# A change to a kernel

A Trainium2 kernel in Tile. Each change is traced through the code before it is run; then its result is given, and at the end why.

## The inputs

From the reference program:

~~~python
D_MODEL = 1024
BATCH = 1
SEQ = 1024
DEPTH = 1
PLE_DIM = 256
N_HEADS = 8
N_KV = 2
HPG = N_HEADS // N_KV
HEAD_DIM = 64
ROT_DIM = HEAD_DIM // 4
ROPE_THETA = 500000.0
CMP_BLOCK = 32
CMP_STRIDE = 16
CMP_HIDDEN = 128
SEL_BLOCK = 64
SEL_TOPK = 16
WINDOW = 512
Q_BLOCK = 128
CONV_CH = 512
CONV_WIDTH = 31
FFN_DIM = 2816
FFN_CONV_WIDTH = 3
EPS = 1e-6
NEG = -1e30
FORCED_SCORE = 1e6
ATT_W = N_HEADS * HEAD_DIM
KV_W = N_KV * HEAD_DIM
IN_COLS = ATT_W + 6 * KV_W + 3 * N_HEADS + 2 * CONV_CH + 2 * D_MODEL
kernel_name = "hybrid_nsa_conformer_convffn_block"
_first_inputs = setup_inputs
_narrow_inputs = setup_inputs
~~~

The reference program's inputs, by name, type and shape:

~~~text
x: float32 [1, 1024, 1024]
p: float32 [1, 1, 1024, 256]
positions: int32 [1, 1024]
norm_mix_g: float32 [1, 1024]
w_in: float32 [1, 1024, 4376]
pe_k: float32 [1, 32, 64]
pe_v: float32 [1, 32, 64]
cmp_k_w1: float32 [1, 2048, 128]
cmp_k_w2: float32 [1, 128, 64]
cmp_v_w1: float32 [1, 2048, 128]
cmp_v_w2: float32 [1, 128, 64]
conv_dw_w: float32 [1, 31, 1, 512]
conv_dw_b: float32 [1, 512]
conv_ln_g: float32 [1, 512]
conv_ln_b: float32 [1, 512]
w_a: float32 [1, 512, 1024]
w_b: float32 [1, 512, 1024]
w_o: float32 [1, 1024, 1024]
norm_ffn_g: float32 [1, 1024]
w_up: float32 [1, 1024, 5632]
ffn_dw_w: float32 [1, 3, 1, 5632]
ffn_dw_b: float32 [1, 5632]
w_down: float32 [1, 2816, 1024]
norm_ple_g: float32 [1, 1024]
w_ple_gate: float32 [1, 1024, 1024]
w_ple_proj: float32 [1, 256, 1024]
norm_final_g: float32 [1024]
~~~

## The kernel

This version passes the check below.

~~~python
from contextlib import ExitStack
import numpy as np
import concourse.bass as bass
import concourse.tile as tile
from concourse import mybir
from concourse._compat import with_exitstack
F32 = mybir.dt.float32
F32R = mybir.dt.float32r
BF16 = mybir.dt.bfloat16
I32 = mybir.dt.int32
AF = mybir.ActivationFunctionType
OP = mybir.AluOpType
AX = mybir.AxisListType
P = 128
T = 1024
D = 1024
KD = D // P
NCH = T // P
FFN = 2816
NF = FFN // P
CONV_CH = 512
CONV_W = 31
NEG = -1e30
EPS = 1e-6
N_CMP = 63
FG = 2
NGA = 4
C_Q, C_KC, C_VC, C_SEL, C_WIN, C_GLU, C_GA, C_GB = 0, 512, 640, 768, 1024, 1304, 2328, 3352
O_GMIX, O_GFFN, O_GPLE, O_GFIN = 0, 8, 16, 24
O_CW = 32
O_CB = O_CW + 4 * CONV_W
O_LG = O_CB + 4
O_LB = O_LG + 4
O_FW = O_LB + 4
O_FB = O_FW + 44 * 3
O_PEK = O_FB + 44
O_PEV = O_PEK + 16
N_PAR = O_PEV + 16
INV_FREQ = [500000.0 ** (-i / 16.0) for i in range(0, 16, 2)]
INV_FREQ = [float(np.float32(500000.0) ** (-np.float32(i) / np.float32(16))) for i in range(0, 16, 2)]
MAGIC = 12582912.0
TWO_PI = 2.0 * float(np.pi)
PI_1 = 6.28125
PI_2 = 2029.0 / 2.0 ** 20
PI_3 = TWO_PI - PI_1 - PI_2
@with_exitstack
def block_kernel(ctx, tc, xT, pT, pos, par_d, w_in, ck1, ck2, cv1, cv2, w_a, w_b, w_o, w_up, w_down,
                 w_pg, w_pp, outT):
    nc = tc.nc
    sb = ctx.enter_context(tc.tile_pool(name="sb", bufs=1))
    dr = ctx.enter_context(tc.tile_pool(name="dr", bufs=1, space=bass.MemoryType.DRAM))
    BUFS = {"sums": 3, "nm": 4, "rr": 3, "U": 16, "K": 4, "V": 4, "PS": 4, "PW": 4, "Q": 2, "PT": 2, "H": 4, "M": 4, "raw": 2, "wh": 2, "wl": 2}
    count = [0]
    def t(tag, shape, dt=F32):
        count[0] += 1
        return sb.tile(shape, dt, name=f"{tag}_{count[0]}", tag=tag, bufs=BUFS.get(tag, 1))
    PB = {}
    psum = [None, None]
    def psum_banks(**banks):
        if psum[0] is not None:
            psum[0].__exit__(None, None, None)
        psum[0] = tc.tile_pool(name="ps", bufs=1, space=bass.MemoryType.PSUM, reuse_waits="tile")
        psum[1] = psum[0].__enter__()
        PB.clear()
        PB.update(banks)
    def ps(tag, shape):
        count[0] += 1
        return psum[1].tile(shape, F32, name=f"ps{tag}_{count[0]}", tag="ps" + tag, bufs=PB[tag])
    psum_banks(A=2, PT=2, O=1, F=1)
    def f(ap):
        return ap.bitcast(F32)
    def split_w(raw, shape, hi_tag="wh", lo_tag="wl"):
        hi = t(hi_tag, shape, F32R)
        lo = t(lo_tag, shape, F32R)
        nc.scalar.activation(hi, raw, AF.Copy)
        nc.gpsimd.tensor_tensor(lo, raw, f(hi), op=OP.subtract)
        return hi, lo
    def load_w(src, shape, hi_tag="wh", lo_tag="wl", raw_tag="raw"):
        raw = t(raw_tag, shape)
        nc.sync.dma_start(raw, src)
        return split_w(raw, shape, hi_tag, lo_tag)
    def mm3(out, lh, ll, rh, rl, start, stop):
        nc.tensor.matmul(out, lh, rh, start=start, stop=False)
        nc.tensor.matmul(out, lh, rl, start=False, stop=False)
        nc.tensor.matmul(out, ll, rh, start=False, stop=stop)
    def wcols(w, c0, n, k0=0, k1=KD):
        return w[k0 * P:k1 * P, c0:c0 + n].rearrange("(k p) c -> p k c", p=P)
    par = sb.tile([P, N_PAR], F32, name="par")
    nc.sync.dma_start(par, par_d)
    ident = sb.tile([P, P], F32, name="ident")
    nc.gpsimd.memset(ident, 0.0)
    nc.gpsimd.affine_select(out=ident, in_=ident, pattern=[[-1, P]], compare_op=OP.not_equal, fill=1.0,
                            base=0, channel_multiplier=1)
    ones = sb.tile([P, 1], F32, name="ones")
    nc.vector.memset(ones, 1.0)
    Rs = sb.tile([P, T], F32, name="Rs")
    rT = sb.tile([P, NCH], F32, name="rT")
    rTs = sb.tile([P, NCH], F32, name="rTs")
    mhalf = sb.tile([P, NCH], F32, name="mhalf")
    nc.vector.memset(mhalf, -0.5)
    HALF = [slice(0, 512), slice(512, 1024)]
    def rstd(sq):
        pt = ps("F", [P, NCH])
        for c in range(NCH):
            nc.tensor.matmul(pt[:, c:c + 1], sq[c // 4][:, (c % 4) * P:(c % 4 + 1) * P], ones, start=True, stop=True)
        nc.vector.tensor_scalar(rT, pt, 1.0 / D, EPS, op0=OP.mult, op1=OP.add)
        nc.gpsimd.tensor_tensor(rT, rT, mhalf, op=OP.pow)
        for hf in range(2):
            pr = ps("PT", [P, 512])
            for c in range(4):
                cc = hf * 4 + c
                nc.tensor.matmul(pr[:, c * P:(c + 1) * P], rT[:, cc:cc + 1].to_broadcast([P, P]), ident,
                                 start=True, stop=True)
            nc.scalar.activation(Rs[:, HALF[hf]], pr, AF.Copy)
    def split_gain(j, src, goff, uh, ul):
        g = par[:, goff + j:goff + j + 1]
        nc.scalar.activation(uh, src, AF.Copy, scale=g)
        nc.vector.scalar_tensor_tensor(ul, src, g, f(uh), op0=OP.mult, op1=OP.subtract)
    def new_sq():
        return [t("PW", [P, 512]) for _ in range(2)]
    def add_sq(j, src, sq, eng):
        for hf in range(2):
            if j == 0:
                nc.scalar.activation(sq[hf], src[:, HALF[hf]], AF.Square)
            else:
                s = t("PW", [P, 512])
                nc.scalar.activation(s, src[:, HALF[hf]], AF.Square)
                eng.tensor_tensor(sq[hf], sq[hf], s, op=OP.add)
    uh = [t("U", [P, T], F32R) for _ in range(KD)]
    ul = [t("U", [P, T], F32R) for _ in range(KD)]
    sq = new_sq()
    xts = []
    w_first = load_w(wcols(w_in, C_GLU, P), [P, KD, P])
    for k in range(KD):
        xt = t("H" if k < 4 else "M", [P, T])
        nc.sync.dma_start(xt, xT[k * P:(k + 1) * P, :])
        split_gain(k, xt, O_GMIX, uh[k], ul[k])
        xts.append(xt)
    for k in range(KD):
        add_sq(k, xts[k], sq, nc.vector)
    rstd(sq)
    nc.vector.tensor_scalar(rTs, rT, 0.125, None, op0=OP.mult)
    rTh = sb.tile([P, NCH], F32, name="rTh")
    nc.vector.tensor_scalar(rTh, rT, 0.5, None, op0=OP.mult)
    scr = t("Q", [P, T])
    msk = sb.tile([P, 6, P], BF16, name="msk")
    nc.gpsimd.memset(scr, 0.0)
    nc.gpsimd.affine_select(out=scr[:, 0:P], in_=scr[:, 0:P], pattern=[[-1, P]], compare_op=OP.is_ge,
                            fill=NEG, base=0, channel_multiplier=1)
    nc.gpsimd.affine_select(out=scr[:, P:2 * P], in_=scr[:, P:2 * P], pattern=[[1, P]],
                            compare_op=OP.is_gt, fill=NEG, base=0, channel_multiplier=-1)
    cms = scr[:, 512:632]
    nc.gpsimd.affine_select(out=cms, in_=cms, pattern=[[-16, 120]], compare_op=OP.is_ge, fill=NEG,
                            base=16 * 56 - 31, channel_multiplier=1)
    nc.vector.memset(msk, 0.0)
    nc.vector.tensor_copy(msk[:, 5, :], scr[:, 0:P])
    nc.vector.tensor_copy(msk[:, 0, :], scr[:, P:2 * P])
    cmask = sb.tile([P, 120], BF16, name="cmask")
    nc.vector.tensor_copy(cmask, cms)
    valid = sb.tile([P, 1], F32, name="valid")
    nc.gpsimd.memset(valid, 1.0)
    nc.gpsimd.affine_select(out=valid, in_=valid, pattern=[[0, 1]], compare_op=OP.is_ge, fill=0.0,
                            base=-31, channel_multiplier=1)
    NP = NCH + 1
    posi = sb.tile([P, NP], I32, name="posi")
    nc.vector.memset(posi, 0)
    nc.sync.dma_start(posi[:, 0:NCH], bass.AP(tensor=pos.tensor, offset=pos.offset, ap=[[1, P], [P, NCH]]))
    nc.sync.dma_start(posi[0:N_CMP, NCH:NP],
                      bass.AP(tensor=pos.tensor, offset=pos.offset + 31, ap=[[16, N_CMP], [1, 1]]))
    posf = sb.tile([P, NP], F32, name="posf")
    nc.vector.tensor_copy(posf, posi)
    tg = t("PW", [P, 256])
    inv = tg[:, 0:8]
    for i in range(8):
        nc.vector.memset(inv[:, i:i + 1], INV_FREQ[i])
    cosT = sb.tile([P, NP, 8], F32, name="cosT")
    sinT = sb.tile([P, NP, 8], F32, name="sinT")
    ang = tg[:, 16:16 + NP * 8].rearrange("p (c i) -> p c i", i=8)
    kk = tg[:, 128:128 + NP * 8].rearrange("p (c i) -> p c i", i=8)
    nc.vector.tensor_tensor(ang, posf[:, :, None].to_broadcast([P, NP, 8]),
                            inv[:, None, :].to_broadcast([P, NP, 8]), op=OP.mult)
    nc.vector.tensor_scalar(kk, ang, 1.0 / TWO_PI, MAGIC, op0=OP.mult, op1=OP.add)
    nc.vector.tensor_scalar(kk, kk, -MAGIC, None, op0=OP.add)
    for cst in (PI_1, PI_2, PI_3):
        nc.vector.scalar_tensor_tensor(ang, kk, -cst, ang, op0=OP.mult, op1=OP.add)
    PIF = 3.1415925
    nc.vector.tensor_scalar(ang, ang, PIF, -PIF, op0=OP.min, op1=OP.max)
    nc.scalar.activation(sinT, ang, AF.Sin)
    nc.vector.tensor_scalar(ang, ang, TWO_PI / 4, None, op0=OP.add)
    nc.vector.tensor_scalar(kk, ang, PIF, -TWO_PI, op0=OP.is_gt, op1=OP.mult)
    nc.vector.tensor_tensor(ang, ang, kk, op=OP.add)
    nc.vector.tensor_scalar(ang, ang, PIF, -PIF, op0=OP.min, op1=OP.max)
    nc.scalar.activation(cosT, ang, AF.Sin)
    def rope(v, cos, sin, shape):
        n = int(np.prod(shape[1:]))
        tm = t("PW", [P, 4, 64])
        tm = [tm[:, i, :] for i in range(4)]
        def vw(a):
            a = a[:shape[0], :n]
            if len(shape) == 4:
                return a.rearrange("p (a b c) -> p a b c", b=shape[2], c=shape[3])
            if len(shape) == 3:
                return a.rearrange("p (a b) -> p a b", b=shape[2])
            return a
        tm = [vw(a) for a in tm]
        lo = (slice(None),) * (len(shape) - 1) + (slice(0, 8),)
        hi = (slice(None),) * (len(shape) - 1) + (slice(8, 16),)
        x1, x2 = v[lo], v[hi]
        e = nc.vector
        e.tensor_tensor(tm[0], x1, cos, op=OP.mult)
        e.tensor_tensor(tm[1], x2, sin, op=OP.mult)
        e.tensor_tensor(tm[2], x2, cos, op=OP.mult)
        e.tensor_tensor(tm[3], x1, sin, op=OP.mult)
        e.tensor_tensor(x1, tm[0], tm[1], op=OP.subtract)
        e.tensor_tensor(x2, tm[2], tm[3], op=OP.add)
    def z_tile(wh, wl, o=0):
        pz = ps("A", [P, T])
        for k in range(KD):
            for hf in range(2):
                s = slice(hf * 512, (hf + 1) * 512)
                mm3(pz[:, s], wh[:, k, o:o + P], wl[:, k, o:o + P], uh[k][:, s], ul[k][:, s],
                    k == 0, k == KD - 1)
        return pz
    pending = []
    def bg(n):
        for _ in range(min(n, len(pending))):
            pending.pop(0)()
    nc.vector.tensor_scalar(par[:, O_CW:O_CB], par[:, O_CW:O_CB], 0.5, None, op0=OP.mult)
    cw = par[:, O_CW:O_CB].rearrange("p (j k) -> p j k", k=CONV_W)
    acc = [None] * 4
    def conv_tap(j, y, tap):
        s = CONV_W - 1 - tap
        a = acc[j]
        w = cw[:, j, tap:tap + 1]
        if s == 0:
            nc.vector.tensor_scalar(a, y, w, par[:, O_CB + j:O_CB + j + 1], op0=OP.mult, op1=OP.add)
        else:
            nc.vector.scalar_tensor_tensor(a[:, s:], y[:, :T - s], w, a[:, s:], op0=OP.mult, op1=OP.add)
    def start_conv(j, y):
        acc[j] = t("H", [P, T])
        conv_tap(j, y, CONV_W - 1)
    for j in range(4):
        wa = w_first if j == 0 else load_w(wcols(w_in, C_GLU + j * P, P), [P, KD, P])
        pa = z_tile(*wa)
        ya = t("Q", [P, T])
        nc.vector.tensor_tensor(ya, pa, Rs, op=OP.mult)
        wb = load_w(wcols(w_in, C_GLU + 512 + j * P, P), [P, KD, P])
        pb = z_tile(*wb)
        yb = t("Q", [P, T])
        nc.vector.tensor_tensor(yb, pb, Rs, op=OP.mult)
        nc.scalar.activation(yb, yb, AF.Tanh, scale=0.5)
        y = t("PS", [P, T])
        nc.vector.scalar_tensor_tensor(y, yb, 1.0, ya, op0=OP.add, op1=OP.mult)
        pending.append(lambda j=j, y=y: start_conv(j, y))
        for tap in range(CONV_W - 2, -1, -1):
            pending.append(lambda j=j, y=y, tap=tap: conv_tap(j, y, tap))
    c_d = dr.tile([CONV_CH, T], F32, name="c_d")
    def ln_half(hf):
        nt = [t("PS", [P, 2, CONV_CH]) for _ in range(2)]
        st = []
        def one(c):
            n = nt[c // 2][:, c % 2, :]
            pt = ps("PT", [P, CONV_CH])
            for j in range(4):
                cc = hf * 4 + c
                nc.tensor.transpose(pt[:, j * P:(j + 1) * P], acc[j][:, cc * P:(cc + 1) * P], ident)
            nc.scalar.activation(n, pt, AF.Copy)
            s6 = t("s6", [P, 6])
            nc.vector.bn_stats(s6, n)
            mv = t("mv", [P, 2])
            nc.vector.bn_aggr(mv, s6)
            rs = t("lrs", [P, 1])
            nc.vector.tensor_scalar(rs, mv[:, 1:2], EPS, None, op0=OP.add)
            nc.gpsimd.tensor_tensor(rs, rs, mhalf[:, 0:1], op=OP.pow)
            nc.vector.tensor_scalar(n, n, mv[:, 0:1], rs, op0=OP.subtract, op1=OP.mult)
        def back(j):
            pt = ps("PT", [P, 512])
            for c in range(4):
                nc.tensor.transpose(pt[:, c * P:(c + 1) * P], nt[c // 2][:, c % 2, j * P:(j + 1) * P], ident)
            v = t("PW", [P, 512])
            nc.scalar.activation(v, pt, AF.Identity, scale=par[:, O_LG + j:O_LG + j + 1],
                                 bias=par[:, O_LB + j:O_LB + j + 1])
            th = t("PW", [P, 512])
            nc.scalar.activation(th, v, AF.Tanh, scale=0.5)
            nc.vector.scalar_tensor_tensor(v, th, 1.0, v, op0=OP.add, op1=OP.mult)
            nc.sync.dma_start(c_d[j * P:(j + 1) * P, hf * 512:(hf + 1) * 512], v)
        for c in range(4):
            pending.append(lambda c=c: one(c))
        for j in range(4):
            pending.append(lambda j=j: back(j))
    ln_half(0)
    ln_half(1)
    ga_d = dr.tile([D, T], F32, name="ga_d")
    gb_d = dr.tile([D, T], F32, name="gb_d")
    for j in range(NGA):
        pz = z_tile(*load_w(wcols(w_in, C_GA + j * P, P), [P, KD, P]))
        g_t = t("Q", [P, T])
        nc.vector.tensor_tensor(g_t, pz, Rs, op=OP.mult)
        nc.scalar.activation(g_t, g_t, AF.Tanh, scale=0.5)
        nc.sync.dma_start(ga_d[j * P:(j + 1) * P, :], g_t)
    kcmp = sb.tile([P, 2, 64], F32R, name="kcmp")
    vcmp = sb.tile([64, 2, P], F32R, name="vcmp")
    def compress(col0, w1, w2, ope, is_k):
        pz = z_tile(*load_w(wcols(w_in, col0, P), [P, KD, P]))
        zr = t("Q", [P, T])
        nc.vector.tensor_tensor(zr, pz, Rs, op=OP.mult)
        zv = zr.rearrange("p (m two) -> p two m", two=2)
        x32 = t("Q", [P, 2, 512])
        for pr in range(2):
            for g in range(2):
                nc.scalar.activation(x32[pr * 64:(pr + 1) * 64, g, :], zv[g * 64:(g + 1) * 64, pr, :], AF.Copy)
        xh, xl = split_w(x32, [P, 2, 512], "M", "M")
        w1v = w1.rearrange("(j p) h -> p j h", p=P)
        kt = t("K", [P, 1024])
        pacc = kt[:, 0:128]
        h1 = kt[:, 128:254].rearrange("p (n g) -> p n g", g=2)
        s = kt[:, 256:382].rearrange("p (n g) -> p n g", g=2)
        w2t = kt[:, 384:448]
        kv = kt[0:64, 512:640].rearrange("p (g d) -> p g d", d=64)
        kd = kt[0:64, 640:896].rearrange("p (g a d) -> p g a d", a=2, d=64)
        phid = ps("O", [P, N_CMP, 2])
        for h8 in range(2):
            raw = t("raw", [P, 8, P])
            nc.sync.dma_start(raw, w1v[:, h8 * 8:(h8 + 1) * 8, :])
            hi, lo = split_w(raw, [P, 8, P], "V", "V")
            prod = t("PT", [P, 8, P])
            pe = par[:, ope + h8 * 8:ope + h8 * 8 + 8]
            nc.gpsimd.tensor_tensor(prod, raw, pe[:, :, None].to_broadcast([P, 8, P]), op=OP.mult)
            nc.vector.tensor_reduce(kt[:, 896:1024] if h8 else pacc, prod.rearrange("p j h -> p h j"), AX.X, OP.add)
            for j in range(8):
                jj = h8 * 8 + j
                def mv(x):
                    return x[:, :, jj:jj + 8 * (N_CMP - 1) + 1:8].rearrange("p g n -> p n g")
                mm3(phid, hi[:, j, :], lo[:, j, :], mv(xh), mv(xl), jj == 0, jj == 15)
        pbias = ps("F", [P, 1])
        nc.tensor.matmul(pbias, pacc, ones, start=True, stop=False)
        nc.tensor.matmul(pbias, kt[:, 896:1024], ones, start=False, stop=True)
        bias = t("cbias", [P, 1])
        nc.vector.tensor_copy(bias, pbias)
        nc.scalar.activation(h1, phid, AF.Identity, bias=bias)
        nc.vector.tensor_tensor(s, h1, h1, op=OP.mult)
        nc.vector.tensor_scalar(s, s, 0.044715, 1.0, op0=OP.mult, op1=OP.add)
        nc.vector.tensor_tensor(s, s, h1, op=OP.mult)
        nc.scalar.activation(s, s, AF.Tanh, scale=float(np.sqrt(2.0 / np.pi)))
        nc.vector.scalar_tensor_tensor(h1, s, 1.0, h1, op0=OP.add, op1=OP.mult)
        nc.sync.dma_start(w2t, w2)
        po = ps("F", [64, 2, 64])
        for g in range(2):
            nc.tensor.matmul(po[0:N_CMP, g, :], h1[:, :, g], w2t, start=True, stop=True)
        nc.vector.memset(kv, 0.0)
        nc.scalar.activation(kv[0:N_CMP], po[0:N_CMP], AF.Copy, scale=0.5)
        if is_k:
            rope(kv[:, :, 0:16], cosT[0:64, NCH:NP, :].to_broadcast([64, 2, 8]),
                 sinT[0:64, NCH:NP, :].to_broadcast([64, 2, 8]), [64, 2, 8])
            pk = ps("F", [P, 2, 64])
            nc.vector.tensor_copy(kd, kv[:, :, None, :].to_broadcast([64, 2, 2, 64]))
            for g in range(2):
                nc.tensor.transpose(pk[:, g, :], kd[:, g].rearrange("p a d -> p (a d)"), ident[0:64, 0:64])
            nc.scalar.activation(kcmp, pk, AF.Copy)
            nc.vector.tensor_tensor(kcmp[64:P], pk[64:P], f(kcmp[64:P]), op=OP.subtract)
        else:
            nc.scalar.activation(vcmp[:, :, 0:64], kv, AF.Copy)
            nc.vector.tensor_tensor(vcmp[:, :, 64:P], kv, f(vcmp[:, :, 0:64]), op=OP.subtract)
    compress(C_KC, ck1, ck2, O_PEK, True)
    compress(C_VC, cv1, cv2, O_PEV, False)
    gates = sb.tile([P, NCH, 24], F32, name="gates")
    def token_cols(c0, n, tags, evac):
        hs = [load_w(wcols(w_in, c0, n, h * 4, h * 4 + 4), [P, 4, n], *tags) for h in range(2)]
        for c in range(NCH):
            pz = ps("F" if c % 2 else "O", [P, n])
            for k in range(KD):
                wh, wl = hs[k // 4]
                cs = slice(c * P, (c + 1) * P)
                mm3(pz, uh[k][:, cs], ul[k][:, cs], wh[:, k % 4, :], wl[:, k % 4, :], k == 0, k == KD - 1)
            evac(c, pz)
    kst, vst = {}, {}
    def kv_branch(br, c0, n, tags):
        zt = [t("M", [P, 4, 256]) for _ in range(2)]
        for g in range(2):
            kst[br, g] = t("K", [P, T], F32R)
        def evac(c, pz):
            z = zt[c // 4]
            nc.scalar.activation(z[:, c % 4, :], pz[:, 0:256], AF.Copy, scale=rT[:, c:c + 1])
            if n > 256:
                nc.scalar.activation(gates[:, c, :], pz[:, 256:n], AF.Tanh, scale=rTh[:, c:c + 1])
            if c % 4 != 3:
                return
            h4 = c // 4
            kview = z[:, :, 0:P].rearrange("p c (g d) -> p c g d", d=64)[:, :, :, 0:16]
            cs = slice(h4 * 4, h4 * 4 + 4)
            rope(kview, cosT[:, cs, None, :].to_broadcast([P, 4, 2, 8]),
                 sinT[:, cs, None, :].to_broadcast([P, 4, 2, 8]), [P, 4, 2, 8])
            vst[br, h4] = v = t("V", [P, 4, 2, P], F32R)
            vz = z[:, :, P:256].rearrange("p c (g d) -> p c g d", d=64)
            nc.scalar.activation(v[:, :, :, 0:64], vz, AF.Copy)
            nc.gpsimd.tensor_tensor(v[:, :, :, 64:P], vz, f(v[:, :, :, 0:64]), op=OP.subtract)
            for g in range(2):
                kd = t("PW", [P, 4, 2, 64])
                for a in range(2):
                    nc.scalar.activation(kd[:, :, a, :], z[:, :, g * 64:(g + 1) * 64], AF.Copy)
                pk = ps("PT", [P, 512])
                for i in range(4):
                    nc.tensor.transpose(pk[:, i * P:(i + 1) * P], kd[:, i].rearrange("p a d -> p (a d)"), ident)
                dst = kst[br, g][:, h4 * 512:(h4 + 1) * 512]
                nc.scalar.activation(dst, pk, AF.Copy)
                nc.vector.tensor_tensor(dst[64:P], pk[64:P], f(dst[64:P]), op=OP.subtract)
        token_cols(c0, n, tags, evac)
    kv_branch("win", C_WIN, 280, ("wh", "wl"))
    kv_branch("sel", C_SEL, 256, ("Q", "PT"))
    nc.vector.tensor_scalar(gates, gates, 0.5, 0.5, op0=OP.mult, op1=OP.add)
    q_d = dr.tile([2, T, 256], F32, name="q_d")
    for g in range(2):
        def evac_q(c, pz, g=g):
            z = t("M", [P, 4, 64])
            nc.scalar.activation(z, pz, AF.Copy, scale=rTs[:, c:c + 1])
            rope(z[:, :, 0:16], cosT[:, c, None, :].to_broadcast([P, 4, 8]),
                 sinT[:, c, None, :].to_broadcast([P, 4, 8]), [P, 4, 8])
            nc.sync.dma_start(q_d[g, c * P:(c + 1) * P, :], z)
        token_cols(C_Q + g * 256, 256, (("wh", "wl"), ("Q", "PT"))[g], evac_q)
    bg(len(pending))
    psum_banks(S=2, PT=3, O=2, F=1)
    nc.vector.tensor_scalar(gates[:, 0, 0:8], gates[:, 0, 0:8], valid, None, op0=OP.mult)
    oT = [t("H", [P, T]) for _ in range(4)]
    jobs = [(c, g, pair) for c in range(NCH) for g in range(2) for pair in range(2)]
    quota = [26, 24, 20, 16, 16, 15, 15, 12]
    delayed = {}
    clock = [0]
    def later(n, fn):
        delayed.setdefault(clock[0] + n, []).append(fn)
    def tick():
        for fn in delayed.pop(clock[0], []):
            fn()
        clock[0] += 1
    def gate_matmuls():
        tiles = [(C_GA, j, ga_d) for j in range(NGA, KD)] + [(C_GB, j, gb_d) for j in range(KD)]
        nxt = load_w(wcols(w_in, tiles[0][0] + tiles[0][1] * P, P), [P, KD, P])
        for n, (_, j, dst) in enumerate(tiles):
            w = nxt
            for hf in range(2):
                if hf == 0 and n + 1 < len(tiles):
                    jn = tiles[n + 1][0] + tiles[n + 1][1] * P
                    nxt = load_w(wcols(w_in, jn, P), [P, KD, P])
                pz = ps("F", [P, 512])
                s = slice(hf * 512, (hf + 1) * 512)
                for k in range(KD):
                    for i, (wa, ua) in enumerate(((w[0], uh), (w[0], ul), (w[1], uh))):
                        nc.tensor.matmul(pz, wa[:, k, :], ua[k][:, s], start=k == 0 and i == 0,
                                         stop=k == KD - 1 and i == 2)
                        if not (k == KD - 1 and i == 2):
                            yield
                def out(j=j, s=s, pz=pz, dst=dst):
                    g_t = t("M", [P, 512])
                    nc.vector.tensor_tensor(g_t, pz, Rs[:, s], op=OP.mult)
                    def out2():
                        nc.scalar.activation(g_t, g_t, AF.Tanh, scale=0.5)
                        nc.sync.dma_start(dst[j * P:(j + 1) * P, s], g_t)
                    later(1, out2)
                out()
                yield
    filler = gate_matmuls()
    def blocks_of(br, c):
        lo = 0 if br == "sel" or c < 4 else c - 4
        return list(range(lo, c + 1))
    def runs_of(br, c):
        bl = blocks_of(br, c)
        n = len(bl)
        if br == "win" and n == 5:
            return [(bl[0], 2, 0, 0), (bl[2], 3, 2 * P, 3)]
        if n <= 4:
            return [(bl[0], n, 0, 6 - n)]
        n0 = (n + 1) // 2
        return [(bl[0], n0, 0, 1), (bl[n0], n - n0, n0 * P, 6 - n + n0)]
    Qs, probs, pOs, pcs = {}, {}, {}, {}
    mrow = msk.rearrange("p a b -> p (a b)")
    def q_load(c, g):
        qr = t("M", [P, 4, 2, 64])
        qv = q_d[g, c * P:(c + 1) * P, :].rearrange("p (h d) -> p h d", d=64)
        for a in range(2):
            nc.sync.dma_start(qr[:, :, a, :], qv)
        Qs[c, g] = qr
    def q_prep(c, g):
        qr = Qs[c, g]
        pq = ps("PT", [P, 4, P])
        for h in range(4):
            nc.tensor.transpose(pq[:, h, :], qr[:, h].rearrange("p a d -> p (a d)"), ident)
        Q = Qs[c, g] = t("Q", [P, 4, 2, P], F32R)
        nc.scalar.activation(Q[:, :, 0, :], pq, AF.Copy)
        nc.vector.tensor_tensor(Q[:, :, 1, :], pq, f(Q[:, :, 0, :]), op=OP.subtract)
    def score_steps(c, g, pair):
        steps = []
        for b, br in ((1, "sel"), (2, "win")):
            runs = runs_of(br, c)
            W = len(blocks_of(br, c)) * P
            st = {}
            def step(a, r, br=br, b=b, runs=runs, W=W, st=st):
                Q, K = Qs[c, g], kst[br, g]
                h = 2 * pair + a
                if r == 0:
                    if a == 0:
                        st["sums"] = t("sums", [P, 2])
                    st["p"] = probs[c, g, br, h] = t("PS", [P, T]) if br == "sel" else t("PW", [P, 640])
                    st["nm"] = t("nm", [P, 2])
                p, nm, sums = st["p"], st["nm"], st["sums"]
                i0, n, o, m0 = runs[r]
                pS = ps("S", [P, 512])
                for v in range(2):
                    nc.tensor.matmul(pS[:, :n * P], Q[:, h, v, :], K[:, i0 * P:(i0 + n) * P], start=v == 0,
                                     stop=v == 1)
                nc.vector.tensor_tensor_reduce(out=p[:, o:o + n * P], in0=pS[:, :n * P],
                                               in1=mrow[:, m0 * P:(m0 + n) * P], scale=-1.0,
                                               scalar=nm[:, 0:1] if r else 3e38, op0=OP.add, op1=OP.min,
                                               accum_out=nm[:, r:r + 1])
                if r + 1 < len(runs):
                    return
                def ex():
                    nc.scalar.activation(p[:, :W], p[:, :W], AF.Exp, bias=nm[:, r:r + 1], scale=-1.0,
                                         accum_out=sums[:, a:a + 1])
                later(1, ex)
                if a == 1:
                    def norm():
                        rr = t("rr", [P, 2])
                        nc.vector.reciprocal(rr, sums)
                        for x in range(2):
                            y = probs[c, g, br, 2 * pair + x]
                            i = b * 8 + g * 4 + 2 * pair + x
                            nc.gpsimd.tensor_scalar(y[:, :W], y[:, :W], rr[:, x:x + 1], gates[:, c, i:i + 1],
                                                    op0=OP.mult, op1=OP.mult)
                    later(2, norm)
            for a in range(2):
                for r in range(len(runs)):
                    steps.append(lambda a=a, r=r, step=step: step(a, r))
        return steps
    def cmp_scores(c, g):
        Q = Qs[c, g]
        pS = ps("S", [P, 4, 64])
        for h in range(4):
            for v in range(2):
                nc.tensor.matmul(pS[:, h, :], Q[:, h, v, :], kcmp[:, g, :], start=v == 0, stop=v == 1)
        p = pcs[c, g] = t("M", [P, 4, 64])
        nm = t("nmc", [P, 4])
        sums = t("sumc", [P, 4])
        nc.vector.tensor_tensor(p, pS, cmask[:, None, 56 - 8 * c:120 - 8 * c].to_broadcast([P, 4, 64]), op=OP.add)
        nc.vector.tensor_reduce(nm, p, AX.X, OP.max)
        nc.gpsimd.tensor_tensor(p, p, nm[:, :, None].to_broadcast([P, 4, 64]), op=OP.subtract)
        def b1():
            nc.scalar.activation(p, p, AF.Exp)
        def b2():
            nc.vector.tensor_reduce(sums, p, AX.X, OP.add)
            rr = t("rrc", [P, 4])
            nc.vector.reciprocal(rr, sums)
            for h in range(4):
                nc.gpsimd.tensor_scalar(p[:, h, :], p[:, h, :], rr[:, h:h + 1],
                                        gates[:, c, g * 4 + h:g * 4 + h + 1], op0=OP.mult, op1=OP.mult)
        later(1, b1)
        later(2, b2)
    def cmp_out(c, g):
        pc = pcs[c, g]
        pT_ = ps("PT", [P, 4, P])
        for h in range(4):
            nc.tensor.transpose(pT_[0:64, h, :], pc[:, h, :], ident)
        pt = t("PT", [P, 2, 4, P], F32R)
        nc.scalar.activation(pt[0:64, 0], pT_[0:64], AF.Copy)
        nc.vector.tensor_tensor(pt[0:64, 1], pT_[0:64], f(pt[0:64, 0]), op=OP.subtract)
        def pv():
            pO = pOs[c, g] = ps("O", [P, 4, P])
            for a in range(2):
                nc.tensor.matmul(pO, vcmp[:, g, :], pt[0:64, a], start=a == 0, stop=False, skip_group_check=True)
        later(1, pv)
    def out_steps(c, g, pair):
        todo = [(br, i, kb) for br in ("sel", "win") for i, kb in enumerate(blocks_of(br, c))]
        cols = slice(2 * pair, 2 * pair + 2)
        def step(n):
            two = todo[n:n + 2]
            m = len(two)
            last = n + 2 >= len(todo)
            pT_ = ps("PT", [P, 2, 2, P])
            for x, (br, i, kb) in enumerate(two):
                for a in range(2):
                    nc.tensor.transpose(pT_[:, x, a, :], probs[c, g, br, 2 * pair + a][:, i * P:(i + 1) * P], ident)
            pt = t("PT", [P, 2, 2, 2, P], F32R)
            nc.scalar.activation(pt[:, 0, :m], pT_[:, :m], AF.Copy)
            def rest():
                nc.vector.tensor_tensor(pt[:, 1, :m], pT_[:, :m], f(pt[:, 0, :m]), op=OP.subtract)
            def pv():
                pO = pOs[c, g]
                for x, (br, i, kb) in enumerate(two):
                    for a in range(2):
                        nc.tensor.matmul(pO[:, cols], vst[br, kb // 4][:, kb % 4, g, :], pt[:, a, x], start=False,
                                         stop=last and x == m - 1 and a == 1, skip_group_check=True)
                if last and pair == 1:
                    later(1, lambda: flush(c, g))
            later(1, pv)
            return rest
        return [lambda n=n: step(n) for n in range(0, len(todo), 2)]
    def flush(c, g):
        pO = pOs[c, g]
        tm = t("M", [64, 4, P])
        nc.scalar.activation(tm, pO[64:P], AF.Copy)
        def add():
            for par_ in range(2):
                for hh in range(2):
                    h = 2 * hh + par_
                    nc.vector.tensor_tensor(oT[2 * g + hh][par_ * 64:(par_ + 1) * 64, c * P:(c + 1) * P],
                                            pO[0:64, h, :], tm[:, h, :], op=OP.add)
        later(1, add)
    with tc.manual_schedule(engines={nc.tensor.engine, nc.scalar.engine, nc.vector.engine, nc.gpsimd.engine}):
        q_load(0, 0)
        q_load(0, 1)
        q_prep(0, 0)
        for i in range(-1, len(jobs)):
            outs = out_steps(*jobs[i]) if i >= 0 else []
            sc = score_steps(*jobs[i + 1]) if i + 1 < len(jobs) else []
            n = max(len(outs) + (i >= 0 and jobs[i][2] == 0), len(sc), 4)
            fill = quota[jobs[max(i, 0)][0]] if i >= 0 else 0
            if i >= 0 and i + 1 == len(jobs):
                fill = 400
            for s in range(n):
                rest = None
                k = s - (n - len(outs))
                if i >= 0 and s == 0 and jobs[i][2] == 0:
                    cmp_out(*jobs[i][:2])
                if 0 <= k < len(outs):
                    rest = outs[k]()
                if s < len(sc):
                    sc[s]()
                if rest is not None:
                    rest()
                if i + 1 < len(jobs) and s == n // 2 - 1 and jobs[i + 1][2] == 0:
                    cmp_scores(*jobs[i + 1][:2])
                if i + 2 < len(jobs) and s == n - 2 and jobs[i + 2][2] == 0:
                    q_prep(*jobs[i + 2][:2])
                if i + 4 < len(jobs) and s == n - 1 and jobs[i + 4][2] == 0:
                    q_load(*jobs[i + 4][:2])
                tick()
                for _ in range(fill * (s + 1) // n - fill * s // n):
                    next(filler, None)
        while delayed:
            tick()
    psum_banks(A=2, PT=2, O=1, F=1)
    tb = []
    ch, cl = [], []
    for j in range(4):
        cr = t("M", [P, T])
        nc.sync.dma_start(cr, c_d[j * P:(j + 1) * P, :])
        hi, lo = t("U", [P, T], F32R), t("U", [P, T], F32R)
        nc.scalar.activation(hi, cr, AF.Copy, scale=0.5)
        nc.vector.scalar_tensor_tensor(lo, cr, 0.5, f(hi), op0=OP.mult, op1=OP.subtract)
        ch.append(hi)
        cl.append(lo)
    def half_k(wd, j, xh, xl, w):
        pz = ps("A", [P, T])
        o = (j % 2) * P
        for k in range(4):
            for hf in range(2):
                s = slice(hf * 512, (hf + 1) * 512)
                mm3(pz[:, s], w[0][:, k, o:o + P], w[1][:, k, o:o + P], xh[k][:, s], xl[k][:, s], k == 0, k == 3)
        return pz
    for j in range(KD):
        if j % 2 == 0:
            w = load_w(wcols(w_b, j * P, 256, 0, 4), [P, 4, 256])
        pz = half_k(w_b, j, ch, cl, w)
        g_t = t("M", [P, T])
        nc.sync.dma_start(g_t, gb_d[j * P:(j + 1) * P, :])
        b = t("U", [P, T])
        nc.vector.scalar_tensor_tensor(b, g_t, 1.0, pz, op0=OP.add, op1=OP.mult)
        tb.append(b)
    oh, ol = [], []
    for k in range(4):
        hi, lo = t("K", [P, T], F32R), t("V", [P, T], F32R)
        nc.scalar.activation(hi, oT[k], AF.Copy)
        nc.vector.tensor_tensor(lo, oT[k], f(hi), op=OP.subtract)
        oh.append(hi)
        ol.append(lo)
    mtags = ["PS"] * 4 + ["Q"] * 2 + ["PT"] * 2 + ["U"] * 8
    mh, ml = [], []
    for j in range(KD):
        if j % 2 == 0:
            w = load_w(wcols(w_a, j * P, 256, 0, 4), [P, 4, 256])
        pz = half_k(w_a, j, oh, ol, w)
        g_t = t("M", [P, T])
        nc.sync.dma_start(g_t, ga_d[j * P:(j + 1) * P, :])
        nc.vector.scalar_tensor_tensor(g_t, g_t, 1.0, pz, op0=OP.add, op1=OP.mult)
        nc.gpsimd.tensor_tensor(g_t, g_t, tb[j], op=OP.add)
        hi, lo = t(mtags[2 * j], [P, T], F32R), t(mtags[2 * j + 1], [P, T], F32R)
        nc.scalar.activation(hi, g_t, AF.Copy, scale=0.5)
        nc.vector.scalar_tensor_tensor(lo, g_t, 0.5, f(hi), op0=OP.mult, op1=OP.subtract)
        mh.append(hi)
        ml.append(lo)
    h = []
    vh, vl = [], []
    u2tags = ["K"] * 4 + ["V"] * 4 + ["U"] * 8
    sq2 = new_sq()
    for j in range(KD):
        w = load_w(wcols(w_o, j * P, P), [P, KD, P])
        ht = t("H" if j < 4 else "M", [P, T])
        nc.sync.dma_start(ht, xT[j * P:(j + 1) * P, :])
        pz = ps("A", [P, T])
        for k in range(KD):
            for hf in range(2):
                s = slice(hf * 512, (hf + 1) * 512)
                mm3(pz[:, s], w[0][:, k, :], w[1][:, k, :], mh[k][:, s], ml[k][:, s], k == 0, k == KD - 1)
        nc.vector.tensor_tensor(ht, ht, pz, op=OP.add)
        h.append(ht)
        hi, lo = t(u2tags[2 * j], [P, T], F32R), t(u2tags[2 * j + 1], [P, T], F32R)
        split_gain(j, ht, O_GFFN, hi, lo)
        add_sq(j, ht, sq2, nc.gpsimd)
        vh.append(hi)
        vl.append(lo)
    rstd(sq2)
    def up_tile(cc):
        w = load_w(wcols(w_up, cc * P, P), [P, KD, P])
        pz = ps("A", [P, T])
        for k in range(KD):
            for hf in range(2):
                s = slice(hf * 512, (hf + 1) * 512)
                mm3(pz[:, s], w[0][:, k, :], w[1][:, k, :], vh[k][:, s], vl[k][:, s], k == 0, k == KD - 1)
        zr = t("U", [P, T])
        nc.vector.tensor_tensor(zr, pz, Rs, op=OP.mult)
        a = t("U", [P, T])
        fw = par[:, O_FW + 3 * cc:O_FW + 3 * cc + 3]
        nc.scalar.activation(a, zr, AF.Identity, scale=fw[:, 2:3], bias=par[:, O_FB + cc:O_FB + cc + 1])
        nc.vector.scalar_tensor_tensor(a[:, 1:], zr[:, :T - 1], fw[:, 1:2], a[:, 1:], op0=OP.mult, op1=OP.add)
        nc.vector.scalar_tensor_tensor(a[:, 2:], zr[:, :T - 2], fw[:, 0:1], a[:, 2:], op0=OP.mult, op1=OP.add)
        return a
    def up_pair(c, tag):
        a = up_tile(c)
        g_t = up_tile(NF + c)
        th = t("U", [P, T])
        nc.scalar.activation(th, g_t, AF.Tanh, scale=0.5)
        nc.vector.scalar_tensor_tensor(a, th, 1.0, a, op0=OP.add, op1=OP.mult)
        nc.gpsimd.tensor_tensor(a, a, g_t, op=OP.mult)
        hi, lo = t(tag, [P, T], F32R), t(tag, [P, T], F32R)
        nc.scalar.activation(hi, a, AF.Copy, scale=0.5)
        nc.vector.scalar_tensor_tensor(lo, a, 0.5, f(hi), op0=OP.mult, op1=OP.subtract)
        return hi, lo
    def down_group(cs, fs):
        ws = [load_w(w_down[c * P:(c + 1) * P, :], [P, D], "Q", "PT") for c in cs]
        for j in range(KD):
            for hf in range(2):
                s = slice(hf * 512, (hf + 1) * 512)
                pd = ps("O" if hf else "PT", [P, 512])
                for i in range(len(cs)):
                    js = slice(j * P, (j + 1) * P)
                    mm3(pd, ws[i][0][:, js], ws[i][1][:, js], fs[i][0][:, s], fs[i][1][:, s], i == 0,
                        i == len(cs) - 1)
                nc.vector.tensor_tensor(h[j][:, s], h[j][:, s], pd, op=OP.add)
    prev = None
    for g0 in range(0, NF, FG):
        cs = list(range(g0, min(g0 + FG, NF)))
        fs = [up_pair(c, "PS" if (g0 // FG) % 2 else "U") for c in cs]
        if prev is not None:
            down_group(*prev)
        prev = (cs, fs)
    down_group(*prev)
    ph, pl = [], []
    for k in range(2):
        raw = t("raw", [P, T])
        nc.sync.dma_start(raw, pT[k * P:(k + 1) * P, :])
        hi, lo = split_w(raw, [P, T], "PS", "PS")
        ph.append(hi)
        pl.append(lo)
    sq3 = new_sq()
    vh, vl = [], []
    for j in range(KD):
        hi, lo = t(u2tags[2 * j], [P, T], F32R), t(u2tags[2 * j + 1], [P, T], F32R)
        split_gain(j, h[j], O_GPLE, hi, lo)
        add_sq(j, h[j], sq3, nc.gpsimd)
        vh.append(hi)
        vl.append(lo)
    rstd(sq3)
    sq4 = new_sq()
    for j in range(KD):
        if j % 4 == 0:
            wp = load_w(wcols(w_pp, j * P, 512, 0, 2), [P, 2, 512], "Q", "PT")
        w = load_w(wcols(w_pg, j * P, P), [P, KD, P])
        pz = ps("A", [P, T])
        for k in range(KD):
            for hf in range(2):
                s = slice(hf * 512, (hf + 1) * 512)
                mm3(pz[:, s], w[0][:, k, :], w[1][:, k, :], vh[k][:, s], vl[k][:, s], k == 0, k == KD - 1)
        g_t = t("U", [P, T])
        nc.vector.tensor_tensor(g_t, pz, Rs, op=OP.mult)
        nc.scalar.activation(g_t, g_t, AF.Tanh, scale=0.5)
        for hf in range(2):
            s = slice(hf * 512, (hf + 1) * 512)
            pp = ps("O" if hf else "PT", [P, 512])
            o = (j % 4) * P
            for k in range(2):
                mm3(pp, wp[0][:, k, o:o + P], wp[1][:, k, o:o + P], ph[k][:, s], pl[k][:, s], k == 0, k == 1)
            nc.vector.scalar_tensor_tensor(g_t[:, s], g_t[:, s], 1.0, pp, op0=OP.add, op1=OP.mult)
        nc.vector.scalar_tensor_tensor(h[j], g_t, 0.5, h[j], op0=OP.mult, op1=OP.add)
        add_sq(j, h[j], sq4, nc.vector)
    rstd(sq4)
    psum[0].__exit__(None, None, None)
    for j in range(KD):
        nc.vector.scalar_tensor_tensor(h[j], h[j], par[:, O_GFIN + j:O_GFIN + j + 1], Rs, op0=OP.mult,
                                       op1=OP.mult)
        nc.sync.dma_start(outT[j * P:(j + 1) * P, :], h[j])
def kernel(x, p, positions, norm_mix_g, w_in, pe_k, pe_v, cmp_k_w1, cmp_k_w2, cmp_v_w1, cmp_v_w2, conv_dw_w,
           conv_dw_b, conv_ln_g, conv_ln_b, w_a, w_b, w_o, norm_ffn_g, w_up, ffn_dw_w, ffn_dw_b, w_down,
           norm_ple_g, w_ple_gate, w_ple_proj, norm_final_g):
    import concourse.bacc as _bacc
    from concourse.bass_utils import run_bass_kernel_spmd as _run
    def cols(v):
        return np.asarray(v).reshape(-1, P).T
    def taps(w, k):
        w = np.asarray(w).reshape(k, -1, P)
        return w.transpose(2, 1, 0).reshape(P, -1)
    packed = np.concatenate([
        cols(norm_mix_g[0]), cols(norm_ffn_g[0]), cols(norm_ple_g[0]), cols(norm_final_g),
        taps(conv_dw_w[0], CONV_W), cols(conv_dw_b[0]), cols(conv_ln_g[0]), cols(conv_ln_b[0]),
        taps(ffn_dw_w[0], 3), cols(ffn_dw_b[0]), cols(pe_k[0]), cols(pe_v[0])], axis=1)
    ins = [("xT", np.asarray(x)[0].T), ("pT", np.asarray(p)[0, 0].T), ("pos", np.asarray(positions)[0]),
           ("par", packed), ("w_in", w_in[0]), ("ck1", cmp_k_w1[0]), ("ck2", cmp_k_w2[0]),
           ("cv1", cmp_v_w1[0]), ("cv2", cmp_v_w2[0]), ("w_a", w_a[0]), ("w_b", w_b[0]), ("w_o", w_o[0]),
           ("w_up", w_up[0]), ("w_down", w_down[0]), ("w_pg", w_ple_gate[0]), ("w_pp", w_ple_proj[0])]
    nc = _bacc.Bacc("TRN2", target_bir_lowering=False, num_devices=1)
    arrays, args = {}, []
    for name, a in ins:
        a = np.ascontiguousarray(a)
        arrays[f"in_{name}"] = a
        args.append(nc.dram_tensor(f"in_{name}", a.shape, mybir.dt.from_np(a.dtype), kind="ExternalInput").ap())
    args.append(nc.dram_tensor("outT", (D, T), F32, kind="ExternalOutput").ap())
    with tile.TileContext(nc) as tc:
        block_kernel(tc, *args)
    r = _run(nc, [arrays], core_ids=[0])
    return np.ascontiguousarray(r.results[0]["outT"].T)[None]
~~~

## The check

Each version is built for the chip and then run in the instruction-level simulator with its race detector on. The run must end, and the outputs must be finite and agree with the reference within bounds. A version can fail by a data race, a semaphore race, a deadlock, NaN or inf, wrong values, a read of memory that it has not written, or a refusal by the build. The simulator fills memory that was never written with NaN and refuses most reads of bytes that still belong to an earlier tile. Tile gives a tile its slot at its first write; tiles of one tag take their slots in the order in which the code first writes them, while other ready work may be reordered; a deadlock over slots is found when the kernel is built.

## Change 1, to the kernel above

~~~diff
--- before.py
+++ after.py
@@ -228,6 +228,7 @@
     nc.vector.tensor_scalar(par[:, O_CW:O_CB], par[:, O_CW:O_CB], 0.5, None, op0=OP.mult)
     cw = par[:, O_CW:O_CB].rearrange("p (j k) -> p j k", k=CONV_W)
     acc = [None] * 4
+    conv_y = []
     def conv_tap(j, y, tap):
         s = CONV_W - 1 - tap
         a = acc[j]
@@ -251,9 +252,7 @@
         nc.scalar.activation(yb, yb, AF.Tanh, scale=0.5)
         y = t("PS", [P, T])
         nc.vector.scalar_tensor_tensor(y, yb, 1.0, ya, op0=OP.add, op1=OP.mult)
-        pending.append(lambda j=j, y=y: start_conv(j, y))
-        for tap in range(CONV_W - 2, -1, -1):
-            pending.append(lambda j=j, y=y, tap=tap: conv_tap(j, y, tap))
+        conv_y.append(y)
     c_d = dr.tile([CONV_CH, T], F32, name="c_d")
     def ln_half(hf):
         nt = [t("PS", [P, 2, CONV_CH]) for _ in range(2)]
@@ -300,16 +299,18 @@
         nc.sync.dma_start(ga_d[j * P:(j + 1) * P, :], g_t)
     kcmp = sb.tile([P, 2, 64], F32R, name="kcmp")
     vcmp = sb.tile([64, 2, P], F32R, name="vcmp")
-    def compress(col0, w1, w2, ope, is_k):
+    def compress_in(col0):
         pz = z_tile(*load_w(wcols(w_in, col0, P), [P, KD, P]))
         zr = t("Q", [P, T])
         nc.vector.tensor_tensor(zr, pz, Rs, op=OP.mult)
         zv = zr.rearrange("p (m two) -> p two m", two=2)
-        x32 = t("Q", [P, 2, 512])
+        x32 = t("M", [P, 2, 512])
         for pr in range(2):
             for g in range(2):
                 nc.scalar.activation(x32[pr * 64:(pr + 1) * 64, g, :], zv[g * 64:(g + 1) * 64, pr, :], AF.Copy)
-        xh, xl = split_w(x32, [P, 2, 512], "M", "M")
+        return x32
+    def compress(x32, tag, w1, w2, ope, is_k):
+        xh, xl = split_w(x32, [P, 2, 512], tag, tag)
         w1v = w1.rearrange("(j p) h -> p j h", p=P)
         kt = t("K", [P, 1024])
         pacc = kt[:, 0:128]
@@ -318,23 +319,21 @@
         w2t = kt[:, 384:448]
         kv = kt[0:64, 512:640].rearrange("p (g d) -> p g d", d=64)
         kd = kt[0:64, 640:896].rearrange("p (g a d) -> p g a d", a=2, d=64)
+        pbias = ps("F", [P, 1])
         phid = ps("O", [P, N_CMP, 2])
-        for h8 in range(2):
-            raw = t("raw", [P, 8, P])
-            nc.sync.dma_start(raw, w1v[:, h8 * 8:(h8 + 1) * 8, :])
-            hi, lo = split_w(raw, [P, 8, P], "V", "V")
-            prod = t("PT", [P, 8, P])
-            pe = par[:, ope + h8 * 8:ope + h8 * 8 + 8]
-            nc.gpsimd.tensor_tensor(prod, raw, pe[:, :, None].to_broadcast([P, 8, P]), op=OP.mult)
-            nc.vector.tensor_reduce(kt[:, 896:1024] if h8 else pacc, prod.rearrange("p j h -> p h j"), AX.X, OP.add)
-            for j in range(8):
-                jj = h8 * 8 + j
+        for q4 in range(4):
+            raw = t("raw", [P, 4, P])
+            nc.sync.dma_start(raw, w1v[:, q4 * 4:(q4 + 1) * 4, :])
+            hi, lo = split_w(raw, [P, 4, P], "PW", "PW")
+            pe = par[:, ope + q4 * 4:ope + q4 * 4 + 4]
+            nc.gpsimd.tensor_tensor(raw, raw, pe[:, :, None].to_broadcast([P, 4, P]), op=OP.mult)
+            nc.vector.tensor_reduce(pacc, raw.rearrange("p j h -> p h j"), AX.X, OP.add)
+            nc.tensor.matmul(pbias, pacc, ones, start=q4 == 0, stop=q4 == 3)
+            for j in range(4):
+                jj = q4 * 4 + j
                 def mv(x):
                     return x[:, :, jj:jj + 8 * (N_CMP - 1) + 1:8].rearrange("p g n -> p n g")
                 mm3(phid, hi[:, j, :], lo[:, j, :], mv(xh), mv(xl), jj == 0, jj == 15)
-        pbias = ps("F", [P, 1])
-        nc.tensor.matmul(pbias, pacc, ones, start=True, stop=False)
-        nc.tensor.matmul(pbias, kt[:, 896:1024], ones, start=False, stop=True)
         bias = t("cbias", [P, 1])
         nc.vector.tensor_copy(bias, pbias)
         nc.scalar.activation(h1, phid, AF.Identity, bias=bias)
@@ -361,10 +360,14 @@
         else:
             nc.scalar.activation(vcmp[:, :, 0:64], kv, AF.Copy)
             nc.vector.tensor_tensor(vcmp[:, :, 64:P], kv, f(vcmp[:, :, 0:64]), op=OP.subtract)
-    compress(C_KC, ck1, ck2, O_PEK, True)
-    compress(C_VC, cv1, cv2, O_PEV, False)
+    xk = compress_in(C_KC)
+    xv = compress_in(C_VC)
+    for j in range(4):
+        start_conv(j, conv_y[j])
+        for tap in range(CONV_W - 2, -1, -1):
+            conv_tap(j, conv_y[j], tap)
     gates = sb.tile([P, NCH, 24], F32, name="gates")
-    def token_cols(c0, n, tags, evac):
+    def token_cols(c0, n, tags, evac, nbg=0):
         hs = [load_w(wcols(w_in, c0, n, h * 4, h * 4 + 4), [P, 4, n], *tags) for h in range(2)]
         for c in range(NCH):
             pz = ps("F" if c % 2 else "O", [P, n])
@@ -373,6 +376,7 @@
                 cs = slice(c * P, (c + 1) * P)
                 mm3(pz, uh[k][:, cs], ul[k][:, cs], wh[:, k % 4, :], wl[:, k % 4, :], k == 0, k == KD - 1)
             evac(c, pz)
+            bg(nbg)
     kst, vst = {}, {}
     def kv_branch(br, c0, n, tags):
         zt = [t("M", [P, 4, 256]) for _ in range(2)]
@@ -416,7 +420,10 @@
             rope(z[:, :, 0:16], cosT[:, c, None, :].to_broadcast([P, 4, 8]),
                  sinT[:, c, None, :].to_broadcast([P, 4, 8]), [P, 4, 8])
             nc.sync.dma_start(q_d[g, c * P:(c + 1) * P, :], z)
-        token_cols(C_Q + g * 256, 256, (("wh", "wl"), ("Q", "PT"))[g], evac_q)
+        token_cols(C_Q + g * 256, 256, ("wh", "wl"), evac_q, 1)
+        if g == 0:
+            compress(xk, "Q", ck1, ck2, O_PEK, True)
+            compress(xv, "PT", cv1, cv2, O_PEV, False)
     bg(len(pending))
     psum_banks(S=2, PT=3, O=2, F=1)
     nc.vector.tensor_scalar(gates[:, 0, 0:8], gates[:, 0, 0:8], valid, None, op0=OP.mult)
@@ -456,7 +463,7 @@
                         nc.sync.dma_start(dst[j * P:(j + 1) * P, s], g_t)
                     later(1, out2)
                 out()
-                yield
+                yield True
     filler = gate_matmuls()
     def blocks_of(br, c):
         lo = 0 if br == "sel" or c < 4 else c - 4
@@ -607,6 +614,7 @@
         q_load(0, 0)
         q_load(0, 1)
         q_prep(0, 0)
+        goal = done = 0
         for i in range(-1, len(jobs)):
             outs = out_steps(*jobs[i]) if i >= 0 else []
             sc = score_steps(*jobs[i + 1]) if i + 1 < len(jobs) else []
@@ -625,15 +633,18 @@
                     sc[s]()
                 if rest is not None:
                     rest()
-                if i + 1 < len(jobs) and s == n // 2 - 1 and jobs[i + 1][2] == 0:
+                if i + 1 < len(jobs) and s == 0 and jobs[i + 1][2] == 0:
                     cmp_scores(*jobs[i + 1][:2])
                 if i + 2 < len(jobs) and s == n - 2 and jobs[i + 2][2] == 0:
                     q_prep(*jobs[i + 2][:2])
                 if i + 4 < len(jobs) and s == n - 1 and jobs[i + 4][2] == 0:
                     q_load(*jobs[i + 4][:2])
                 tick()
-                for _ in range(fill * (s + 1) // n - fill * s // n):
-                    next(filler, None)
+                goal += fill / n
+                while done < goal:
+                    done += 1
+                    if next(filler, None):
+                        break
         while delayed:
             tick()
     psum_banks(A=2, PT=2, O=1, F=1)
~~~

### Trace

1. The hunks, in order.
- `conv_y = []` is added. The GLU loop appends `y` (tag PS) to it and no longer queues taps in `pending`.
- `compress` is split. `compress_in(col0)` does the projection and leaves `x32` in tag M (was Q). `compress(x32, tag, ...)` splits it into tag Q or PT.
- Inside `compress`, the weight loop runs as four quarters. `raw` is [P,4,P], hi/lo are in PW (was V), and `prod` is dropped in favour of an in-place product. `pacc` is reused, and `pbias` (PSUM F) is opened before `phid` (PSUM O).
- The calls change: two `compress_in`, then the whole convolution inline.
- `token_cols` gains `nbg` and calls `bg(nbg)`. The Q projection passes 1 and always uses wh/wl. After g == 0 both `compress` calls run.
- The filler yields True after a tile's output. `goal`/`done` replace the quota count, and `cmp_scores` moves to s == 0.

2. Convolution. `start_conv` allocates acc[j] in tag H (4 slots), which held xts[0..3]. Their last readers are the `add_sq` calls, issued long before. The four `y` tiles fill the four PS slots. Does `nt` in `ln_half` take a PS slot too early? Those tiles are created while `y` is live, but a slot is given at first write. That write is in `one`, run from `pending`, after every tap in code order. All taps and `cw` stand before that, so PS drains.

3. Count of `pending`. It now holds only 2 x (4 `one` + 4 `back`) = 16 closures. Q with g=0 runs 8 of them (c = 0..7, one each), and g=1 runs the other 8. `bg(len(pending))` then finds none. Closure 0 needs acc[0..3], all set by the inline loop. The dictionary of names is complete.

4. PSUM in `compress`. A is 2 tiles of 4 KiB (4 banks), PT 2, O 1, F 1: eight banks. `pbias` starts at q4 == 0 and stays open while `phid` accumulates. Would one group's start clear the other's written bits? The Trainium skill's PSUM page limits the clearing to the bank holding the output. F and O are different banks, so both sums survive. `po` takes F after `nc.vector.tensor_copy(bias, pbias)`, the last reader of `pbias`. The preceding F tile is the c = 7 tile of Q g=0, already evacuated in code order. This closes.

5. `pacc`. Quarter 0 reduces into kt[:, 0:128], and the matmul reads it with start. Quarter 1 overwrites the same columns and must wait for that matmul, an overlap on one tile that Tile tracks. Summing four partial biases in PSUM gives the full bias, with start at 0 and stop at 3. The in-place `raw` product comes after both split reads. Values are right: jj = q4*4 + j covers 0..15.

6. Tag PW (4 slots, largest 640 floats = 2560 bytes). Each quarter's hi/lo are 2048 bytes each, two slots per quarter, released by its matmuls. `rope` takes one more after the loop. This closes.

7. Tag M (4 slots). xk and xv hold two from `compress_in` until the splits after Q g=0. `kv_branch("win")` has two `zt`, which fills M at four. `kv_branch("sel")` needs two more, available when win's `zt` are fully evacuated. Does this need rotation past xk? The passing code keeps eight U tiles (vh, vl by `u2tags`) live across all of the FFN while other U tiles come and go, so slots come from a free pool. Then Q's `z` uses the two free ones in turn. M closes.

8. Tags Q and PT for the split inputs. `compress(xk, "Q")` takes two Q slots. The earlier users of Q are the sel weights (`("Q", "PT")`), read by the sel matmuls and then free. xv takes two PT slots in the same way. Q g=1 now uses wh/wl, so it does not collide.

9. Tag K (4 slots by BUFS `"K": 4`). Who holds K when `kt = t("K", [P, 1024])` is first written? In the old order both `compress` calls stood before `kv_branch`, so each `kt` was gone before the keys arrived. In the new order:
- `kv_branch("win")` creates `kst[br, g] = t("K", [P, T], F32R)` for g = 0, 1. These are first written at c = 3 by `nc.scalar.activation(dst, pk, AF.Copy)`: slots 1 and 2.
- `kv_branch("sel")` does the same: slots 3 and 4.
- Q g = 0 runs, then `compress(xk, ...)`. Its `kt` is first written by `nc.vector.tensor_reduce(pacc, ...)`, the fifth K tile in code order.

10. Can any of the four be released first? Their last readers are in `score_steps`: `Q, K = Qs[c, g], kst[br, g]`, then `nc.tensor.matmul(pS[:, :n * P], Q[:, h, v, :], K[...])`. The last trip for g=0 is job (7,0,1), and for g=1 it is job (7,1,1). So the earliest release of a key tile is near the end of attention, for `win` as well as `sel`.

11. Could attention reach that point without `kt`? `cmp_scores(0, 0)` at i = -1 reads `kcmp[:, g, :]` on TensorE. `kcmp` is written from `pk`, which comes from `kd`, a view of `kt`. Attention runs under `manual_schedule` with the tensor engine in code order, so every matmul of job (7,0,1) stands behind that `cmp_scores` matmul. The chain is: `kt` waits for a `kst` release, the release waits for the late score matmuls, those wait for `kcmp`, and `kcmp` waits for `kt`. It is a closed cycle. Moving hi/lo from V to PW relieved V (vst holds its four slots), but `kt` stayed in K. Reordering does not help, since tiles of one tag are first written in code order and `kt` is fifth.

12. Remaining places. With `next(filler, None)` returning True the inner loop breaks, leaving `done` behind `goal`; the next step catches up. In the last job fill = 400 spread over n steps, with a break at each output. Whether all matmuls of the 12 gate tiles are issued depends on the total: 12 x 2 x 24 = 576 yields against the sum of quotas. The quotas sum to 144 per pass over c; times four jobs each that is 576, less the last job's 12, plus 400. There is slack, and any break carries its debt forward. `cmp_scores` at s == 0 needs Qs of the next pair, prepared one job earlier at s == n - 2, or by the initial `q_prep(0, 0)`. These close.

13. Weighing. Steps 2 to 8 and 12 give no fault. Steps 9 to 11 give a slot cycle on tag K that holds on every schedule and is met while the kernel is built, before any value is computed. The forecast is a deadlock over the K slots, at the first write of `kt` in `compress(xk, "Q", ...)`.

Verdict before the run: it deadlocks (chance of passing: 3 in 100).

### Result

The version deadlocked.

~~~text
DeadlockException: Deadlock detected!
Tile raw_259_2233 (needed by I-2234, InstDMACopy from kernel.py::326) is waiting for a slot of tag 'raw' of pool 'sb' (bufs=2); all of that tag's slots are held by raw_253_2191, raw_256_2212.
Tile K_250_2188 (needed by I-2287, InstMemset from kernel.py::349) is waiting for a slot of tag 'K' of pool 'sb' (bufs=4); all of that tag's slots are held by K_132_1216, K_133_1217, K_162_1508, K_163_1509.
Tile psPT_337_2744 (needed by I-2745, InstMatmult from kernel.py::278) is waiting for a slot of tag 'psPT' of pool 'ps' (bufs=2); all of that tag's slots are held by psPT_325_2652, psPT_331_2698.
If the tiles on a line above must be live at the same time, raise bufs= for their tag or give some of them another tag.
  line 835, in kernel: with tile.TileContext(nc) as tc:
~~~

## Trying a fix

Steps 9 to 11 found this fault: K_250_2188 is the `kt` of the first `compress`, and K_132, K_133, K_162 and K_163 are the win and sel keys. The memset of `kv` asks first. raw_259 waits behind the blocked `pacc` reduces; psPT_337 is likely a further consequence.

~~~diff
--- before.py
+++ after.py
@@ -313,5 +313,5 @@
         xh, xl = split_w(x32, [P, 2, 512], tag, tag)
         w1v = w1.rearrange("(j p) h -> p j h", p=P)
-        kt = t("K", [P, 1024])
+        kt = t("PT" if tag == "Q" else "Q", [P, 1024])
         pacc = kt[:, 0:128]
         h1 = kt[:, 128:254].rearrange("p (n g) -> p n g", g=2)
~~~

The first `kt` takes a PT slot freed by the sel weights, while its inputs hold both Q slots. The second takes a Q slot freed by those inputs, while its own inputs hold PT. Up to the end of attention K then carries only the four keys. Each tile is 4096 bytes, as its tag already allows, so space is unchanged. The new risk is the PT handover between the two calls, which follows code order, and a value or PSUM fault the deadlock hid. Passing looks likely. Chance of passing: 87 in 100.

The patched version passed the check.

The run confirms that moving `kt` out of K ends the deadlock and that no second fault stood behind it; the patched version was not run on a chip. The patch cures the cycle and keeps every part of the change. It adds slot waits, among them: one `xv` split waits in PT for the first `kt`, and the second `kt` waits in Q for an `xk` split. The psPT link remains a guess.

## Why change 1 failed

Tile frees a slot only after the last access to its tile, and gives the slots of one tag in the code order of the first writes. Four slots filled by four tiles with readers in late attention therefore admit no fifth whose result an earlier attention matmul needs. The rule follows from the code and the message. Before the change both `kt` tiles came ahead of the `kst` tiles in code order, so their release never waited for a key tile.

On a chip. The build stops while the instructions are being ordered, so no program exists and nothing reaches a chip.

The trace in hindsight. Steps 9 to 11 decided it, by the true cause. Step 9 names `nc.vector.tensor_reduce(pacc, ...)` as the first write of `kt`, which holds in code order. The message names the memset of `kv`, a later write to the same tile, which has no operand to wait for. Step 9 says that in the old order "each `kt` was gone before the keys arrived". The code shows that both `kt` tiles were first written earlier, not that each was gone. With four slots, the second `kt` tile and the two win `kst` tiles could be live together, and that order is safe because the release of a `kt` does not depend on attention.

Recounted and correct: 16 closures in `pending`; 8 PSUM banks; 12 x 2 x 24 = 576 yields; quotas 144 x 4 = 576, less 12, plus 400 = 964.

The patched version keeps the other parts of the change, so its run supports the closings on PW, M, F/O and the filler. For Q and PT it supports them with one `kt` added to each tag, which step 8 did not count. The trace did not foresee the raw and psPT lines, which follow from the K stall or likely do.

To carry over. When a block is moved past the point where long-lived tiles are allocated, count for each tag it uses how many slots those tiles hold there. Then check whether their last readers depend on the moved block's result, directly or through the order of an engine's instructions.
